# A change to a kernel

A Trainium2 kernel in raw Bass. Each change is traced through the code before it is run; then its result is given, and at the end why.

## The inputs

From the reference program:

~~~python
D_MODEL = 1024
BATCH = 1
SEQ = 256
DEPTH = 2
D_MIX = D_MODEL
HG_HEADS = 4
HG_DK = 128
HG_DV = 128
HG_W = HG_HEADS * HG_DV
HG_CHUNK = 64
NSA_HEADS = 8
NSA_KV_HEADS = 2
NSA_DH = 64
NSA_G = NSA_HEADS // NSA_KV_HEADS
NSA_W = NSA_HEADS * NSA_DH
KV_W = NSA_KV_HEADS * NSA_DH
CMP_BLOCK = 32
CMP_STRIDE = 16
CMP_HIDDEN = 128
SLC_BLOCK = 64
SLC_TOPK = 16
SLC_Q_BLOCK = 64
WINDOW = 512
Q_BLOCK = 128
FORCE_SCORE = 1e4
ROPE_THETA = 500000.0
ROPE_DIM = NSA_DH // 4
PLE_DIM = 256
RMS_EPS = 1e-6
IN_SPLITS = (HG_W,) * 5 + (NSA_W,) + (KV_W,) * 6 + (3 * NSA_HEADS, NSA_W)
IN_COLS = 5 * HG_W + NSA_W + 6 * KV_W + 3 * NSA_HEADS + NSA_W
N_EVEN = (DEPTH + 1) // 2
N_ODD = DEPTH // 2
LRU_WIDTH = D_MODEL // 2
LRU_HEADS = 8
LRU_HEAD_DIM = LRU_WIDTH // LRU_HEADS
LRU_CONV = 4
LRU_C = 8.0
LRU_MIN_RAD = 0.9
LRU_MAX_RAD = 0.999
SC_WIDTH = D_MODEL // 2
SC_CONV = 3
EVEN_IN = 2 * LRU_WIDTH + 3 * SC_WIDTH
SGU_WIDTH = D_MODEL // 2
SGU_HEADS = 8
CHUNK = 128
FOX_HEADS = 8
def setup_inputs(seed=0):
    out = dict(first_inputs(seed))
    for name, value in second_inputs(seed + 1).items():
        if name != "x":
            out[name + "_2"] = value
    return out
def setup_inputs(seed=0):
    import zlib
    import numpy as np
    out = dict(_drawn_inputs(seed))
    spreads = {}
    factors = {'hgrn_onorm_g': 4.602,
     'nsa_qnorm_g': 8.0,
     'nsa_knorm_g': 8.0,
     'cmp_pe': 4.902,
     'ple_norm_g': 5.378,
     'lru_ba_2': 8.0,
     'lru_bx_2': 5.257,
     'sgu_norm_2': 5.59,
     'fox_bf_2': 4.945,
     'sgu_b_2': 2.892}
    for name, (base, spread) in spreads.items():
        noise = np.random.default_rng([zlib.crc32(name.encode()), seed]).standard_normal(out[name].shape)
        drawn = base * np.exp(spread * noise) if base else spread * noise
        out[name] = __import__('jax').numpy.asarray(drawn.astype(out[name].dtype))
    for name, factor in factors.items():
        out[name] = (out[name] * factor).astype(out[name].dtype)
    return out
~~~

## The kernel

This version passes the check below. Parts that the changes do not touch are left out, as marked.

~~~python
from contextlib import ExitStack
import numpy as np
import concourse.bass as bass
from concourse import mybir
P = 128
T = 256
NT = T // P
D = 1024
ND = D // P
DEPTH = 2
HALF = 512
NH4 = HALF // P
IN1 = 4376
PLE = 256
FF = 2816
NFF = FF // P
FF_ROUNDS = NFF // 2
# ... lines 18 to 21 left out
SLOTS = 3
PANEL = 2048
# ... lines 24 to 84 left out
NVT = (NVEC + P - 1) // P
# ... lines 86 to 104 left out
def panel_plan():
    loads, load_no, split_no = [], {}, {}
    def put(key, src, c0, n, split=True):
# ... lines 108 to 111 left out
    for block in range(2):
        for l in range(DEPTH):
            for name, src, c0, n in FIRST_PANELS if block == 0 else (EVEN_PANELS, ODD_PANELS)[l]:
                put((name, DEPTH * block + l), src, c0, n, name not in AS_THEY_ARE)
            if block == 1:
                order = [("gate", 0), ("value", 0)]
                for r in range(FF_ROUNDS):
                    order += [("gate", r + 1), ("value", r + 1)] if r + 1 < FF_ROUNDS else []
                    order += [("down", r)]
# ... lines 121 to 123 left out
LOADS, LOAD_NO, SPLIT_NO = panel_plan()
FFN_SLOT = (2, 0, 1)
SPLIT_KEYS = list(SPLIT_NO)
def build(nc, a, out):
    fills = {}
    bank_fills = [0] * 8
    with ExitStack() as ctx:
        def sb(name, cols, dt=F32):
            return ctx.enter_context(nc.sbuf_tensor(name, [P, cols], dt))
        sems = {}
        def sem(name):
            if name not in sems:
                sems[name] = ctx.enter_context(nc.semaphore(name))
            return sems[name]
        PS = ctx.enter_context(nc.psum_tensor("ps", [P, 4096], F32))
        ps = [PS[:, 512 * b:512 * (b + 1)] for b in range(8)]
        psum_full = [sem(f"psum_full{b}") for b in range(8)]
        psum_free = [sem(f"psum_free{b}") for b in range(8)]
        panel_landed = [sem(f"panel_landed{s}") for s in range(SLOTS)]
        high_ready, low_ready = sem("panel_high_ready"), sem("panel_low_ready")
        panel_free = {}
        order_of = {}
        high_from = {}
        split_from = {}
        def v3(t, n, off=0):
# ... lines 149 to 155 stand in the diff
        Y = UW = XF = SQ
        RINV = sb("rinv", T)
        CN = sb("consts", NCONST)
        LM = sb("level_masks", NBLK_LVL * BLK, I32)
        AB = sb("decay_blocks", 8 * BLK)
        VC = sb("vectors", NVT * P)
# ... lines 162 to 166 left out
        SPC = sb("lru_rate", 40)
        W2 = sb("cmp_w2", 256)
        FK = sb("forget_key", 2048)
        FG, KQ = FK[:, 0:1024], FK[:, 1024:2048]
        AD = sb("decay_diag", 1024)
        VH = sb("values_hg", 1024)
        SG = FLV = sb("gate_o", 1024)
        unscaled_at = nc.sbuf_base
        HZ = sb("gate_z", 1024)
# ... lines 176 to 178 left out
        U = nc.alloc_sbuf_tensor_at("unscaled", [P, 4096], F32R, offset=unscaled_at)
# ... lines 180 to 197 left out
        NM = sb("neg_max", 8)
        SM = sb("prob_sums", 8)
# ... lines 200 to 202 left out
        NT16 = sb("head_stats", 16)
        raw, high_slots, low_slots = ([t[:, s * PANEL:(s + 1) * PANEL] for s in range(SLOTS)] for t in (RAW, HI, LO))
        def const(name):
            at, n = CONST_COLS[name]
            return CN[:, at:at + n]
        def vec(name, n=0, m=1):
# ... lines 209 to 214 stand in the diff
        kz = KZ[:, :].rearrange("p (k par g t) -> p k par g t", k=2, par=2, g=2)
        ad = AD[:, :].rearrange("p (h n t) -> p h n t", h=4, n=NT)
        ac = v3(AC, 4)
        vh = v3(VH, NT)
        vt = VT[:, :].rearrange("p (k n d) -> p k n d", k=2, n=NT)
        gates = GT[:, :].rearrange("p (n a) -> p n a", n=NT)
# ... lines 221 to 224 left out
        flevel = {0: FG}
# ... lines 226 to 234 left out
        vrows = v3(QN, 8)
        def panel_size(n):
            name, l, *r = LOADS[n][0]
            return {"kw0": ND * P, "kw1": ND * VG, "ff": ND * 8}.get(name, PANEL)
        def full(eng, name):
            b, k = fills[name]
            eng.wait_ge(psum_full[b], k + 1)
        def free(name):
            return psum_free[fills[name][0]]
        def drained(eng, name):
            b, k = fills[name]
            eng.wait_ge(psum_free[b], k + 1)
# ... lines 247 to 274 left out
        xn_ready = sem("normed_ready")
        yf_ready, yh_ready = sem("mixed_f32_ready"), sem("mixed_high_ready")
        gf_ready, gh_ready = sem("ffn_hidden_f32_ready"), sem("ffn_hidden_high_ready")
# ... lines 278 to 301 left out
        taps_ready, first_back_done = sem("ffn_first_taps_ready"), sem("ffn_second_taps_done")
        silu_ready, act_ready = sem("ffn_silu_ready"), sem("ffn_hidden_ready")
        down_done, half_done = sem("ffn_down_done"), sem("half_by_token_done")
# ... lines 305 to 307 left out
        glu = [v3(t, 4) for t in (SG, HZ)]
        ones, head_ones = const("ones"), const("head_ones")
        ffn_base = {}
        gains = {2 * l: ("norm_g", 8 * l) for l in range(DEPTH)}
        gains.update({2 * DEPTH: ("mix0_norm_2", 0), 2 * DEPTH + 1: ("ffn_norm_2", 0),
                      2 * DEPTH + 2: ("mix1_norm_2", 0), 2 * DEPTH + 3: ("ffn_norm_2", 8)})
        unscaled_no = {n: i for i, n in enumerate(gains)}
# ... lines 315 to 323 stand in the diff
        block = ctx.enter_context(nc.Block())
        @block.tensor
        def _(pe):
            last_done = [None]
            def begin(name, b):
                k = bank_fills[b]
                bank_fills[b] += 1
                fills[name] = (b, k)
                if k > 0:
                    pe.wait_ge(psum_free[b], k)
                return ps[b]
            def done(name, ins):
                order_of[name] = len(order_of)
                ins.then_inc(psum_full[fills[name][0]], 1)
                last_done[0] = name
            next_split = [SLOTS]
            def release(key):
                b, k = fills[last_done[0]]
                freed(key, (psum_full[b], k + 1), order_of[last_done[0]])
            def freed(key, when, place):
                panel_free[key] = when
                while next_split[0] < len(SPLIT_KEYS):
                    q = next_split[0]
                    n = LOAD_NO[SPLIT_KEYS[q]]
                    before, loaded_before = SPLIT_KEYS[q - SLOTS], LOADS[n - SLOTS][0]
# ... lines 349 to 354 left out
            def landed(key):
                n = LOAD_NO[key]
                pe.wait_ge(panel_landed[n % SLOTS], 16 * (n // SLOTS + 1))
# ... lines 358 to 368 left out
            def chunk(dst, w, col, mixed=None, normed=None):
                for k in range(ND):
                    if mixed is not None:
                        pe.wait_ge(y_ready, 4 * mixed + k // 2 + 1)
                    if normed is not None:
                        pe.wait_ge(xn_ready, 8 * normed + k + 1)
                    ins = product3(dst, [t[:, k, col:col + P] for t in w], (xh3[:, k, :], xl3[:, k, :]),
                                   k == 0, k == ND - 1)
                return ins
# ... lines 378 to 395 left out
            def first_two(names, b, keys, nidx, sum_bank=0, sum_at=None):
                x = [(uh[k], ul[k]) if nidx in gains else (xh3[:, k, :], xl3[:, k, :]) for k in range(ND)]
                for i in range(2):
                    if names:
                        begin(names[i], b[i])
                    split(keys[i])
                    for k in range(ND):
                        if sum_at == (i, k):
                            folded_sum(nidx, sum_bank)
                        if i == 0 and nidx in gains:
                            pe.wait_ge(u_ready, 8 * unscaled_no[nidx] + k + 1)
                        elif i == 0:
                            pe.wait_ge(xn_ready, 8 * nidx + k + 1)
                        for j in range(2):
                            ins = product3(ps[b[i]][:, j * T:(j + 1) * T],
                                           [t[:, k, j * P:(j + 1) * P] for t in parts(keys[i])],
                                           x[k], k == 0 and j == 0, True, skip_group_check=True)
                    if names:
                        done(names[i], ins)
                        release(keys[i])
                    else:
                        ins.then_inc(psum_full[b[i]], 1)
# ... lines 418 to 520 left out
            for l in range(DEPTH):
# ... lines 522 to 750 left out
                def output_rows(g, ks):
# ... lines 752 to 755 left out
                    for j in range(2):
                        for k in ks:
                            pe.wait_ge(y_ready, 4 * l + k // 2 + 1)
                            ins = product3(ps[b][:, j * T:(j + 1) * T], [t[:, k, j * P:(j + 1) * P] for t in parts(key)],
                                           (xh3[:, k, :], xl3[:, k, :]), k == 0 and j == 0, True,
                                           skip_group_check=True)
# ... lines 762 to 810 left out
            for l in range(DEPTH):
                L = DEPTH + l
                todo = noting(L)
                if l == 0:
                    def panels(*names):
                        for name, b in names:
                            for g in range(2):
                                two_chunks(f"{name}{g}", b + g, (f"{name}{g}", L),
                                           normed=nidx if (name, g) == ("ga", 0) else None)
# ... lines 820 to 833 left out
                else:
# ... lines 835 to 888 left out
                    def output_rows(g, ks):
# ... lines 890 to 893 left out
                        for j in range(2):
                            for k in ks:
                                pe.wait_ge(y_ready, 4 * L + k // 2 + 1)
                                ins = product3(ps[b][:, j * T:(j + 1) * T], [t[:, k, j * P:(j + 1) * P] for t in parts(key)],
                                               (xh3[:, k, :], xl3[:, k, :]), k == 0 and j == 0, True,
                                               skip_group_check=True)
# ... lines 900 to 926 left out
                    normed_last[nidx] = "fv1"
                nidx += 1
                if l == 0:
                    output(f"wm_{l}_", L)
                else:
# ... lines 932 to 947 stand in the diff
                    if close:
                        slot = (q0 + 2 + 3 * (FF_ROUNDS - 1)) % SLOTS
                        pe.wait_ge(low_ready, q0 + 3 * FF_ROUNDS)
                    else:
                        pe.wait_ge(low_ready, i * 6 + (q0 + 3 * par + 5))
                    pe.wait_ge(act_ready, 2 * i + (par + 1 + FF_ROUNDS * l))
                    w = [v3(t[slot], 2) for t in (high_slots, low_slots)]
                    for g in range(4):
                        if first:
                            begin(f"down{g}_{l}", 4 + g)
                        for j in range(2):
                            c = slice((2 * g + j) * P, (2 * g + j + 1) * P)
                            for k in range(2):
                                ins = product3(ps[4 + g][:, j * T:(j + 1) * T], [w[i][:, k, c] for i in range(2)],
                                               (gh3[par][:, k, :], gl3[par][:, k, :]),
                                               first and j == 0 and k == 0, True,
                                               skip_group_check=True)
                        if close:
                            done(f"down{g}_{l}", ins)
                            if g == 3:
                                release(("down", l, FF_ROUNDS - 1))
                            if g > 1 and l == DEPTH - 1:
# ... lines 970 to 997 stand in the diff
                if l == DEPTH - 1:
                    norm_sum(nidx, 0, (2,))
            norm_sum(nidx, 0, (3,))
            for g in range(4):
                n, c0 = g % 2, 4 * (g // 2)
# ... lines 1003 to 1009 left out
        def _(act):
# ... lines 1011 to 1015 left out
            def f(dst, src, func, **kw):
                return nc.scalar.activation(dst, src, func, **kw)
            def copy_out(name, dst, src):
                full(act, name)
                nc.scalar.copy(dst, src).then_inc(free(name), 1)
            def high_part(n, slot, size=PANEL, when=None, landed=None):
                if landed is None:
                    landed = 16 * (n // SLOTS + 1)
                act.wait_ge(panel_landed[n % SLOTS], landed)
                if when is not None:
                    act.wait_ge(*when)
                nc.scalar.copy(high_slots[slot][:, 0:size], raw[n % SLOTS][:, 0:size]).then_inc(high_ready, 1)
            next_high = [0]
            def split_high(place, most=len(SPLIT_KEYS)):
                while next_high[0] < most:
                    q = next_high[0]
                    key = SPLIT_KEYS[q]
                    if q >= SLOTS and split_from.get(q, 1 << 30) > place or len(key) == 3 and \
                            key not in (("gate", key[1], 0), ("value", key[1], 0)):
                        break
                    n = LOAD_NO[key]
                    high_part(n, q % SLOTS, panel_size(n), panel_free[SPLIT_KEYS[q - SLOTS]] if q >= SLOTS else None)
                    high_from[q] = place
                    next_high[0] += 1
            def split_after(name):
                split_high(order_of[name])
            def input_high(nidx):
                for c in range(ND):
                    act.wait_ge(xf_ready, 8 * nidx + c + 1)
                    nc.scalar.copy(xh3[:, c, :], xf3[:, c, :]).then_inc(xh_ready, 1)
            def mixed_high(m, names, quarters=range(4)):
                for g in quarters:
# ... lines 1048 to 1051 left out
                    nc.scalar.copy(XH[:, g * 512:(g + 1) * 512], Y[:, g * 512:(g + 1) * 512]).then_inc(yh_ready, 1)
            def log_exp():
                nc.scalar.preload_act_table_set(LOG_EXP)
            def unscaled_high(nidx, g):
                for c in (2 * g, 2 * g + 1):
                    f(uh[c], h3[:, c, :], ACT.Identity, scale=vec(gains[nidx][0], gains[nidx][1] + c)).then_inc(uh_ready, 1)
# ... lines 1058 to 1069 left out
            def norm(nidx):
                full(act, f"ms{nidx}")
                f(RINV[:, :], bank(f"ms{nidx}")[:, 0:T], ACT.Ln, bias=EPSC[:, 0:1],
                  scale=1.0 / D).then_inc(free(f"ms{nidx}"), 1)
                drained(act, f"ms{nidx}")
                f(RINV[:, :], RINV[:, :], ACT.Exp, scale=-0.5).then_inc(rinv_ready, 1)
                if nidx < 4 * DEPTH:
                    input_high(nidx)
            def head_rinv(names, dst, width, n):
                for j, name in enumerate(names):
                    full(act, name)
                    w = n // len(names)
                    f(dst[:, j * w:(j + 1) * w], bank(name)[:, 0:w], ACT.Ln, bias=EPSC[:, 0:1],
                      scale=1.0 / width).then_inc(free(name), 1)
                drained(act, names[-1])
                return f(dst, dst, ACT.Exp, scale=-0.5)
            def exps(tag, u, pidx):
# ... lines 1087 to 1090 left out
                for r in range(2):
                    name = f"{tag}S{r}_{u}"
                    for n in range(NT):
                        i = 2 * n + r
                        ins = f(probs[bb][n][:, r, :], bank(name)[:, n * P:n * P + (n + 1) * P], ACT.Exp,
                                bias=NM[:, 4 * bb + i:4 * bb + i + 1], accum_out=SM[:, 4 * bb + i:4 * bb + i + 1])
# ... lines 1097 to 1121 left out
            for l in range(DEPTH):
# ... lines 1123 to 1128 left out
                for g in range(2):
# ... lines 1130 to 1132 left out
                    f(FG[:, s], FG[:, s], ACT.Sigmoid).then_inc(forget_gate_ready, 1)
# ... lines 1134 to 1149 left out
                for place, step, *arg in agenda[l]:
                    if step == "copy" and arg[0] in tanh_dest:
# ... lines 1152 to 1156 left out
                        f(tanh_dest[arg[0]], dest[arg[0]], ACT.Tanh, scale=0.5).then_inc(gate_tanh_ready, 1)
# ... lines 1158 to 1177 left out
                    elif step == "gates":
# ... lines 1179 to 1182 left out
                        f(gates, src[:, :, P:152], ACT.Exp, scale=-1.0).then_inc(free(name), 1)
# ... lines 1184 to 1189 left out
                    elif step == "hidden":
                        full(act, f"hid_{l}")
                        f(SS[:, 0:64], bank(f"hid_{l}")[:, 0:64], ACT.Exp, scale=-1.0).then_inc(hid_exp_ready, 1)
# ... lines 1193 to 1231 left out
                    elif step == "gate_tanh":
                        drained(act, f"hgo0_{l}")
                        drained(act, f"hgo1_{l}")
                        f(SG[:, :], SG[:, :], ACT.Tanh, scale=0.5).then_inc(sig_ready, 1)
# ... lines 1236 to 1267 left out
            for l in range(DEPTH):
                if l == 0:
# ... lines 1270 to 1299 left out
                    for c in range(4):
                        ins = f(QR[:, c * T:(c + 1) * T], HZ[:, c * T:(c + 1) * T], ACT.Tanh,
                                scale=SPC[:, 4 + c:5 + c])
# ... lines 1303 to 1325 left out
                else:
                    squares(nidx, lambda g: drained(act, f"down{g}_0"))
# ... lines 1328 to 1332 left out
                    for g in range(2):
# ... lines 1334 to 1336 left out
                        nc.scalar.copy(kz[64:128, g, 1, :, :], src[64:128]).then_inc(free(f"fk{g}"), 1)
# ... lines 1338 to 1340 left out
                    f(SS[0:8, :], SS[0:8, :], ACT.Ln, bias=EPSC[0:8, 1:2]).then_inc(act_part, 1)
                    split_after("fl")
                    for place, step, *arg in agenda[DEPTH + l]:
# ... lines 1344 to 1361 left out
                        elif step == "zg_norm":
                            log_exp()
                            act.wait_ge(dve_part, 4)
                            link(f(NT16[:, :], NT16[:, :], ACT.Ln, bias=EPSC[:, 0:1], scale=1.0 / 64))
                            f(NT16[:, :], NT16[:, :], ACT.Exp, scale=-0.5).then_inc(act_part, 1)
# ... lines 1367 to 1371 left out
                        split_high(place)
# ... lines 1373 to 1378 left out
                up0 = ffn_base[l]
                w0, b0 = VEC_AT["ffn_conv_w_2"] + l * 3 * 2 * NFF, VEC_AT["ffn_conv_b_2"] + l * 2 * NFF
                n0, q0 = LOAD_NO[("gate", l, 0)], SPLIT_NO[("gate", l, 0)]
                def ffn_high(kind, par, i, when):
                    n = n0 + 3 * par + 2 + kind
                    high_part(n, (q0 + FFN_SLOT[kind]) % SLOTS, when=when, landed=i * 32 + 16 * (n // SLOTS + 1))
# ... lines 1385 to 1445 stand in the diff
            for g in range(4):
                if g % 2 == 0:
                    copy_out(f"out{g}", FK[:, g * 512:(g + 1) * 512], bank(f"out{g}")[:, :])
            for g in range(4):
                n, c0 = g % 2, 512 * (g // 2)
# ... lines 1451 to 1456 left out
        def _(dve):
            steps = [0]
            V = nc.vector
            def step(ins):
                steps[0] += 1
                ins.then_inc(dve_step, 1)
            def settle():
                dve.wait_ge(dve_step, steps[0])
            def link(ins):
                step(ins)
                settle()
            def wide(col, shape):
                return col.to_broadcast(shape)
            def normed(nidx, gain, g0):
# ... lines 1471 to 1473 left out
                def chunk_low(c):
                    dve.wait_ge(xh_ready, 8 * nidx + c + 1)
                    V.tensor_tensor(xl3[:, c, :], xf3[:, c, :], xh3[:, c, :].bitcast(F32),
                                    ALU.subtract).then_inc(xn_ready, 1)
# ... lines 1478 to 1484 left out
            def unscaled_low(nidx, g):
                for c in (2 * g, 2 * g + 1):
                    dve.wait_ge(uh_ready, 8 * unscaled_no[nidx] + c + 1)
                    V.scalar_tensor_tensor(ul[c], h3[:, c, :], vec(gains[nidx][0], gains[nidx][1] + c),
                                           uh[c].bitcast(F32), ALU.mult, ALU.subtract).then_inc(u_ready, 1)
            def scaled(dst, src, factor=None):
                dst, src = (t.rearrange("p (j t) -> p j t", j=2) for t in (dst, src))
                rinv = RINV[:, :].unsqueeze(1).to_broadcast([P, 2, T])
                if factor is None:
                    return V.tensor_tensor(dst, src, rinv, ALU.mult)
                return V.scalar_tensor_tensor(dst, src, factor, rinv, ALU.mult, ALU.mult)
            def scale_out(name, dst, factor=None):
                full(dve, name)
                scaled(dst, bank(name)[:, :], factor).then_inc(free(name), 1)
            def mixed_low(m, i):
                s = slice(i * 512, (i + 1) * 512)
                dve.wait_ge(yh_ready, 4 * m + i + 1)
                V.tensor_tensor(XL[:, s], Y[:, s], XH[:, s].bitcast(F32), ALU.subtract).then_inc(y_ready, 1)
            def low_part(n, slot, count, size=PANEL):
                dve.wait_ge(high_ready, count)
                V.tensor_tensor(low_slots[slot][:, 0:size], raw[n % SLOTS][:, 0:size], high_slots[slot][:, 0:size].bitcast(F32),
                                ALU.subtract).then_inc(low_ready, 1)
# ... lines 1507 to 1515 left out
            def row_max(tag, u, pidx):
# ... lines 1517 to 1520 left out
                both = PS[:, 512 * b:512 * (b + 2)].rearrange("p (r s) -> p r s", r=2)
# ... lines 1522 to 1547 left out
            def add_quarter(name, g):
                full(dve, name)
                s = slice(g * 512, (g + 1) * 512)
                V.tensor_tensor(H[:, s], H[:, s], bank(name)[:, :], ALU.add).then_inc(free(name), 1)
# ... lines 1552 to 1632 left out
            for l in range(DEPTH):
# ... lines 1634 to 1649 left out
                def level(n, g):
# ... lines 1651 to 1673 left out
                    if n == 0:
                        settle()
                        V.tensor_tensor(q, q, FG[:, g * 512:(g + 1) * 512], ALU.mult).then_inc(level_ready, 1)
# ... lines 1677 to 1695 left out
                for place, kind, *arg in agenda[l]:
# ... lines 1697 to 1765 left out
                    elif kind == "cmp_softmax":
# ... lines 1767 to 1774 left out
                        V.tensor_tensor(s4, by_tile("cmp_neg"),
                                        bank(name)[:, 0:256].rearrange("p (n h c) -> p n h c", n=NT, h=8),
                                        ALU.add).then_inc(free(name), 1)
                        drained(dve, name)
                        link(V.tensor_reduce(r2, s3, AX_X, ALU.max))
                        V.tensor_tensor(s3, s3, r2.unsqueeze(2).to_broadcast([P, 16, 16]),
                                        ALU.subtract).then_inc(cmp_shift_ready, 1)
# ... lines 1782 to 1835 left out
                for g in range(4):
# ... lines 1837 to 1840 left out
                    V.tensor_tensor(H[:, s], H[:, s], Y[:, s], ALU.add).then_inc(h_ready, 1)
# ... lines 1842 to 1850 left out
            for l in range(DEPTH):
                if l == 0:
                    split_after(f"pg3_{DEPTH - 1}")
                    normed(nidx, "mix0_norm_2", 0)
                    def taps(name, g, src, dst, wname, n):
                        for back in range(1, n):
                            for j in range(2):
                                c = 2 * g + j
                                d = dst[:, c * T + back:(c + 1) * T]
                                ins = V.scalar_tensor_tensor(d, src(j)[:, 0:T - back],
                                                             vec(wname, 4 * (n - 1 - back) + c), d,
                                                             ALU.mult, ALU.add)
                                if back < n - 1 or j == 0:
                                    step(ins)
                            settle()
                        return ins
# ... lines 1867 to 1901 left out
                    for g in range(2):
                        drained(dve, f"cp{g}")
                        full(dve, f"vb{g}")
                        V.tensor_tensor(QP[:, g * 512:(g + 1) * 512], bank(f"vb{g}")[:, :],
                                        KQ[:, g * 512:(g + 1) * 512], ALU.mult).then_inc(free(f"vb{g}"), 1)
# ... lines 1907 to 1921 left out
                else:
# ... lines 1923 to 1930 left out
                    V.tensor_scalar(SC[0:8, :], bank("fl")[0:8, 0:T], BF[0:8, 0:1], None,
                                    ALU.add).then_inc(free("fl"), 1)
# ... lines 1933 to 1945 left out
                    for place, kind, *arg in agenda[DEPTH + l]:
# ... lines 1947 to 1950 left out
                        elif kind == "zg":
                            dve.wait_ge(act_part, 6)
                            V.tensor_reduce(NT16[:, :], NZ[:, :].rearrange("p (q d) -> p q d", d=64), AX_X,
                                            ALU.add).then_inc(dve_part, 1)
# ... lines 1955 to 1967 left out
                        elif kind in ("sg0", "sg1"):
# ... lines 1969 to 1972 left out
                            for j in range(2):
                                c = 2 * g + j
                                ins = V.scalar_tensor_tensor(
                                    v3(HZ, 4)[:, c, :].rearrange("p (n t) -> p n t", n=NT),
                                    bank(kind)[:, j * T:(j + 1) * T].rearrange("p (n t) -> p n t", n=NT),
                                    vec("sgu_norm_2", c), v3(AC, 4)[:, c:c + 1, :].to_broadcast([P, NT, P]),
                                    ALU.mult, ALU.add)
                            ins.then_inc(free(kind), 1)
                            if g == 1:
                                drained(dve, "sg1")
                                drained(dve, "zu1")
                                for i in range(2):
                                    s = slice(i * 512, (i + 1) * 512)
# ... lines 1986 to 2000 left out
                    add_odd_output(nidx)
                split_after(f"wm_{l}_3")
                w0 = VEC_AT["ffn_conv_w_2"] + l * 3 * 2 * NFF
                n0, q0, up0 = LOAD_NO[("gate", l, 0)], SPLIT_NO[("gate", l, 0)], ffn_base[l]
                def ffn_low(kind, par, i):
                    low_part(n0 + 3 * par + 2 + kind, (q0 + FFN_SLOT[kind]) % SLOTS, 6 * i + (q0 + 3 * par + 3 + kind))
# ... lines 2007 to 2071 stand in the diff
            normed(nidx, "final_norm_2", 0)
            for g in (1, 3):
                full(dve, f"out{g}")
                V.tensor_copy(FK[:, g * 512:(g + 1) * 512], bank(f"out{g}")[:, :]).then_inc(free(f"out{g}"), 1)
        @block.gpsimd
        def _(pool):
# ... lines 2078 to 2080 left out
        def _(sp):
            def slot_empty(n):
                if n >= SLOTS:
                    key = LOADS[n - SLOTS][0]
# ... lines 2085 to 2088 left out
            def load_panel(n):
                (name, l, *r), src, c0, cols = LOADS[n]
                slot_empty(n)
                w = {"gate": "ffn_up_2", "value": "ffn_up_2", "down": "ffn_down_2"}.get(src, src)
# ... lines 2093 to 2095 left out
                elif src in ("gate", "value"):
                    c0 = r[0] * T + (FF if src == "value" else 0)
                elif src == "down":
                    w, c0, cols = w[r[0] * T:(r[0] + 1) * T], 0, D
                nk = w.shape[0] // P
                sp.dma_start(raw[n % SLOTS][:, 0:nk * cols].rearrange("p (k n) -> p k n", k=nk),
                             w[:, c0:c0 + cols].rearrange("(k p) n -> p k n", p=P)).then_inc(panel_landed[n % SLOTS], 16)
# ... lines 2103 to 2114 left out
            def ffn(l):
                n0, q0 = LOAD_NO[("gate", l, 0)], SPLIT_NO[("gate", l, 0)]
                def round_loads(par, i):
                    for kind in range(3):
                        n = n0 + 3 * par + 2 + kind
                        sp.wait_ge(low_ready, 6 * i + (q0 + 3 * par + kind))
# ... lines 2121 to 2127 left out
                        sp.dma_start(dst, src).then_inc(panel_landed[n % SLOTS], 16)
# ... lines 2129 to 2134 left out
            for n, (key, *_) in enumerate(LOADS):
# ... lines 2136 to 2138 left out
                if name == "cmp0":
                    if l > 0:
                        b, k = fills[f"vc_{l - 1}"]
                        sp.wait_ge(psum_full[b], k + 1)
# ... lines 2143 to 2175 left out
    for name, value in [(n, inputs[n]) for n in _INS] + [("const_table", table), ("mask_table", masks)]:
# ... lines 2177 to 2183 left out
~~~

## The check

Each version is built for the chip and then run in the instruction-level simulator with its race detector on. The run must end, and the outputs must be finite and agree with the reference within bounds. A version can fail by a data race, a semaphore race, a deadlock, NaN or inf, wrong values, a read of memory that it has not written, or a refusal by the build. The simulator fills memory that was never written with NaN and refuses most reads of bytes that still belong to an earlier tile. The race detector takes semaphore waits and drains, with what follows from them, as order. Queue order serves between TensorE's matmuls and transposes, except in the row-tile case below; on another engine it does not order a compute instruction's write after an earlier compute instruction's read, whatever the distance. It also counts as data races, when nothing orders them, two engines on one PSUM bank and 32-partition quadrant, reads included; two matmuls from different row tiles of one tiling mode into one bank and quadrant; and two Pool instructions in which different Q7 cores both read or both write the same 16 partitions, the cores being counted from each operand's start partition. A wait on an engine's compute instruction covers its earlier compute instructions. Most reads of SBUF or PSUM bytes last written under another tensor's name are refused, padding included.

## Change 1, to the kernel above

~~~diff
--- before.py
+++ after.py
@@ -149,7 +149,8 @@
             w = t.shape[1] - off
             return t[:, off:off + w].rearrange("p (n w) -> p n w", n=n)
         H = sb("residual", ND * T)
-        XH, XL = sb("input_high", ND * T, F32R), sb("input_low", ND * T, F32R)
+        XP = sb("input_parts", 2 * ND * T, F32R)
+        XH, XL = XP[:, 0:ND * T], XP[:, ND * T:2 * ND * T]
         SQ = sb("squares", ND * T)
         RAW = sb("panels", SLOTS * PANEL)
         HI, LO = sb("panels_high", SLOTS * PANEL, F32R), sb("panels_low", SLOTS * PANEL, F32R)
@@ -209,6 +210,7 @@
             at = VEC_AT[name] + n
             return VC[:, at:at + m]
         h3, xf3, sq3, xh3, xl3 = (v3(t, ND) for t in (H, XF, SQ, XH, XL))
+        x_parts = XP[:, :].rearrange("p (s c t) -> p s c t", s=2, c=ND)
         ident = const("ident")
         K2 = PB[:, 0:1024].rearrange("p (kv g t) -> p kv g t", kv=2, g=2)
         M2 = PT[:, 0:1024].rearrange("p (kv jj g c) -> p kv jj g c", kv=2, jj=16, g=2)
@@ -315,9 +317,13 @@
         uh_ready, u_ready = sem("unscaled_high_ready"), sem("unscaled_ready")
         forget_gate_ready = sem("hg_forget_sigmoid_ready")
         lru_conv_ready = sem("lru_conv_ready")
-        first_taps_done, gate_taps_ready = sem("ffn_first_taps_done"), sem("ffn_last_gate_taps_ready")
+        gate_taps_done, value_taps_done = sem("ffn_gate_taps_done"), sem("ffn_value_taps_done")
+        gate_taps_ready = sem("ffn_last_gate_taps_ready")
         ul, uh = ([U[:, (s * ND + c) * T:(s * ND + c + 1) * T] for c in range(ND)] for s in range(2))
-        first_up = v3(KQ, 4)
+        sums = [v3(t, 4) for t in (KQ, FG)]
+        up_halves = [PS[:, 1024 * h:1024 * (h + 1)].rearrange("p (j s t) -> p j s t", j=2, s=2) for h in range(2)]
+        half_out = sem("ffn_half_copied")
+        N_HALVES = 2 * FF_ROUNDS - 3
         GH, GL = sb("ffn_hidden_high", 1024, F32R), sb("ffn_hidden_low", 1024, F32R)
         hidden = [v3(VH[:, par * 512:(par + 1) * 512], 2) for par in range(2)]
         gh3, gl3 = ([v3(t[:, par * 512:(par + 1) * 512], 2) for par in range(2)] for t in (GH, GL))
@@ -932,16 +938,28 @@
                     two_chunks(f"wm_{l}_3", out_banks[3], ("wo3", L))
                 ffn_base[l] = up0 = [bank_fills[b] for b in range(4)]
                 q0 = SPLIT_NO[("gate", l, 0)]
-                def up(par, i, normed=None):
+                def up(par, i, first=False, last=False):
                     for half in range(2):
-                        b = 2 * par + half
-                        pe.wait_ge(psum_free[b], i + up0[b])
+                        b = 2 * half
+                        pe.wait_ge(psum_free[b], i * 2 + (par + up0[b]))
+                        if first:
+                            pe.wait_ge(psum_free[b + 1], up0[b + 1])
                         pe.wait_ge(low_ready, i * 6 + (q0 + 3 * par + half))
                         slot = (q0 + FFN_SLOT[half]) % SLOTS
                         w = [v3(t[slot], ND) for t in (high_slots, low_slots)]
                         for j in range(2):
-                            ins = chunk(ps[b][:, j * T:(j + 1) * T], w, j * P, None,
-                                        normed if (half, j) == (0, 0) else None)
+                            if last and half == 1:
+                                ins = chunk(ps[b][:, j * T:(j + 1) * T], w, j * P)
+                                continue
+                            both = ps[b + j].rearrange("p (s t) -> p s t", s=2)
+                            for k in range(ND):
+                                if first and (half, j) == (0, 0):
+                                    pe.wait_ge(xn_ready, 8 * nidx + k + 1)
+                                w_high, w_low = (t[:, k, j * P:(j + 1) * P] for t in w)
+                                pe.matmul(both[:, 0, :], w_low, xh3[:, k, :], start=(k == 0), stop=True,
+                                          skip_group_check=True)
+                                ins = pe.matmul(both, w_high, x_parts[:, :, k, :], start=False, stop=True,
+                                                skip_group_check=True)
                         ins.then_inc(psum_full[b], 1)
                 def down(par, i, close=False, first=False):
                     slot = (q0 + FFN_SLOT[2]) % SLOTS
@@ -970,28 +988,30 @@
                                 norm_sum(nidx + 1, 0, (g - 2,))
                     if not close:
                         ins.then_inc(down_done, 1)
-                for b in range(2):
+                for b in (0, 2):
                     pe.wait_ge(psum_free[b], up0[b])
-                first_two(None, (0, 1), [("gate", l, 0), ("value", l, 0)], nidx, 7, (0, 5) if l == 0 else (1, 1))
-                up(1, 0, normed=nidx)
+                first_two(None, (0, 2), [("gate", l, 0), ("value", l, 0)], nidx, 7, (0, 5) if l == 0 else (1, 1))
+                up(1, 0, first=True)
                 down(0, 0, first=True)
                 with pe.Fori(1, FF_ROUNDS // 2) as i:
                     up(0, i)
                     down(1, i - 1)
                     up(1, i)
                     down(0, i)
-                up(0, FF_ROUNDS // 2)
-                for b in range(4):
-                    bank_fills[b] += FF_ROUNDS // 2 + (b < 2)
+                up(0, FF_ROUNDS // 2, last=True)
+                for b in (0, 2):
+                    bank_fills[b] += FF_ROUNDS
                 last_up = f"ffn_up{l}"
-                fills[last_up] = (1, bank_fills[1] - 1)
+                fills[last_up] = (2, bank_fills[2] - 1)
                 order_of[last_up] = len(order_of)
                 for r in range(FF_ROUNDS):
-                    for b, kind in ((0, "gate"), (1, "value")):
+                    for b, kind in ((0, "gate"), (2, "value")):
                         freed((kind, l, r), (psum_full[b], bank_fills[b]), order_of[last_up])
                 down(1, FF_ROUNDS // 2 - 1)
                 for r in range(FF_ROUNDS - 1):
                     freed(("down", l, r), (down_done, (FF_ROUNDS - 1) * (l + 1)), order_of[last_up])
+                for b in (0, 2):
+                    pe.wait_ge(psum_free[b], bank_fills[b])
                 down(0, FF_ROUNDS // 2, close=True)
                 normed_last[nidx] = last_up
                 nidx += 1
@@ -1385,61 +1405,69 @@
                 ffn_high(0, 0, 0, panel_free[SPLIT_KEYS[q0 - 1]])
                 norm(nidx)
                 nidx += 1
-                def rounds(par, i, first=False, last=False):
-                    gate, value = 2 * par, 2 * par + 1
-                    unscaled = first and par == 0
-                    if not last:
-                        if not unscaled:
-                            ffn_high(0, par, i, (psum_full[gate], i + (up0[gate] + 1)))
-                        ffn_high(1, par, i, (psum_full[0], up0[0] + 1) if first and par == 0
-                                 else (psum_full[value], i + (up0[value] + 1)))
-                    else:
-                        n = LOAD_NO[("down", l, FF_ROUNDS - 1)]
-                        high_part(n, (q0 + n - n0) % SLOTS, when=(psum_full[0], up0[0] + FF_ROUNDS // 2 + 1))
-                    if unscaled:
-                        for b in range(2):
-                            act.wait_ge(psum_free[b], up0[b] + 1)
-                    elif last:
-                        act.wait_ge(psum_full[gate], i + (up0[gate] + 1))
-                    else:
-                        for b in (gate, value):
-                            act.wait_ge(psum_full[b], i + (up0[b] + 1))
-                    if not (first and l == 0):
-                        act.wait_ge(gh_ready, 2 * i + (par - 1) + FF_ROUNDS * l if not first else FF_ROUNDS * l)
+                def taps(par, i, half, src):
+                    for j in range(2):
+                        c = 2 * half + j
+                        m = i * 4 + (2 * par + j + half * NFF)
+                        ins = f(glu[par][:, c, :], src[:, j, :], ACT.Identity,
+                                scale=VC[:, bass.ds(m + (w0 + 2 * 2 * NFF), 1)],
+                                bias=VC[:, bass.ds(m + b0, 1)])
+                    return ins
+                def first_round():
+                    ffn_high(1, 0, 0, (psum_full[0], up0[0] + 1))
+                    for b in (0, 2):
+                        act.wait_ge(psum_free[b], up0[b] + 1)
+                    if l > 0:
+                        act.wait_ge(gh_ready, FF_ROUNDS * l)
                     for half in range(2):
-                        if last and half == 1:
-                            ins.then_inc(gate_taps_ready, 1)
-                            act.wait_ge(psum_free[gate], i + (up0[gate] + 1))
-                            f(glu[par][:, 0:2, :], glu[par][:, 0:2, :], ACT.Silu).then_inc(silu_ready, 1)
-                            act.wait_ge(psum_full[value], i + (up0[value] + 1))
-                        for j in range(2):
-                            c = 2 * half + j
-                            m = i * 4 + (2 * par + j + half * NFF)
-                            src = first_up[:, c, :] if unscaled else ps[2 * par + half][:, j * T:(j + 1) * T]
-                            ins = f(glu[par][:, c, :], src, ACT.Identity,
-                                    scale=VC[:, bass.ds(m + (w0 + 2 * 2 * NFF), 1)],
-                                    bias=VC[:, bass.ds(m + b0, 1)])
+                        ins = taps(0, 0, half, sums[0][:, 2 * half:2 * half + 2, :])
                     ins.then_inc(taps_ready, 1)
-                    if not last:
-                        ffn_high(2, par, i, (psum_full[1], up0[1] + 1) if first and par == 0
-                                 else (down_done, 2 * i + (par + (FF_ROUNDS - 1) * l)))
-                    if last:
-                        next_high[0] = q0 + 3 * FF_ROUNDS
-                        split_high(order_of[f"ffn_up{l}"], min(q0 + 3 * FF_ROUNDS + 1, len(SPLIT_KEYS)))
-                    else:
-                        if unscaled:
-                            act.wait_ge(first_taps_done, 2 * l + 1)
-                        else:
-                            act.wait_ge(psum_free[gate], i + (up0[gate] + 1))
-                        f(glu[par][:, 0:2, :], glu[par][:, 0:2, :], ACT.Silu).then_inc(silu_ready, 1)
+                    ffn_high(2, 0, 0, (psum_full[2], up0[2] + 1))
+                def rounds(par, i):
+                    act.wait_ge(gh_ready, i * 2 + (par - 1 + FF_ROUNDS * l))
+                    for half in range(2):
+                        s = slice(2 * half, 2 * half + 2)
+                        full_at = i * 2 + (par + up0[2 * half] + 1)
+                        act.wait_ge(psum_full[2 * half], full_at)
+                        nc.scalar.copy(sums[par][:, s, :], up_halves[half][:, :, 0, :]).then_inc(half_out, 1)
+                        ffn_high(half, par, i, None)
+                    for half in range(2):
+                        act.wait_ge(psum_free[2 * half], i * 2 + (par + up0[2 * half] + 1))
+                        ins = taps(par, i, half, sums[par][:, 2 * half:2 * half + 2, :])
+                    ins.then_inc(taps_ready, 1)
+                    ffn_high(2, par, i, (down_done, 2 * i + (par + (FF_ROUNDS - 1) * l)))
+                def last_round(i):
+                    act.wait_ge(gh_ready, FF_ROUNDS * (l + 1) - 1)
+                    act.wait_ge(psum_full[0], up0[0] + FF_ROUNDS)
+                    nc.scalar.copy(sums[0][:, 0:2, :], up_halves[0][:, :, 0, :]).then_inc(half_out, 1)
+                    act.wait_ge(psum_free[0], up0[0] + FF_ROUNDS)
+                    taps(0, i, 0, sums[0][:, 0:2, :]).then_inc(gate_taps_ready, 1)
+                    n = LOAD_NO[("down", l, FF_ROUNDS - 1)]
+                    high_part(n, (q0 + n - n0) % SLOTS)
+                    silu(0, i)
+                    act.wait_ge(psum_full[2], up0[2] + FF_ROUNDS)
+                    taps(0, i, 1, v3(ps[2], 2)).then_inc(taps_ready, 1)
+                    next_high[0] = q0 + 3 * FF_ROUNDS
+                    split_high(order_of[f"ffn_up{l}"], min(q0 + 3 * FF_ROUNDS + 1, len(SPLIT_KEYS)))
+                def silu(par, i):
+                    act.wait_ge(gate_taps_done, 2 * i + (par + 1 + FF_ROUNDS * l))
+                    f(glu[par][:, 0:2, :], glu[par][:, 0:2, :], ACT.Silu).then_inc(silu_ready, 1)
+                def hidden_high(par, i):
                     act.wait_ge(gf_ready, 2 * i + (par + 1 + FF_ROUNDS * l))
                     nc.scalar.copy(gh3[par], hidden[par]).then_inc(gh_ready, 1)
-                rounds(0, 0, first=True)
-                rounds(1, 0, first=True)
+                first_round()
+                silu(0, 0)
+                hidden_high(0, 0)
+                rounds(1, 0)
+                silu(1, 0)
+                hidden_high(1, 0)
                 with act.Fori(1, FF_ROUNDS // 2) as i:
-                    rounds(0, i)
-                    rounds(1, i)
-                rounds(0, FF_ROUNDS // 2, last=True)
+                    for par in range(2):
+                        rounds(par, i)
+                        silu(par, i)
+                        hidden_high(par, i)
+                last_round(FF_ROUNDS // 2)
+                hidden_high(0, FF_ROUNDS // 2)
                 split_after(f"ffn_up{l}")
             squares(nidx, lambda g: drained(act, f"down{g}_1"))
             norm(nidx)
@@ -2007,65 +2035,80 @@
                 ffn_low(0, 0, 0)
                 normed(nidx, "ffn_norm_2", 8 * l)
                 nidx += 1
-                def rounds(par, i, first=False, last=False):
-                    if first:
-                        for b in range(2):
-                            dve.wait_ge(psum_full[b], up0[b] + 1)
-                            scaled(KQ[:, b * 512:(b + 1) * 512], ps[b]).then_inc(psum_free[b], 1)
-                    if not last:
-                        if not first:
-                            ffn_low(0, par, i)
-                        ffn_low(1, par, i)
-                    else:
-                        n = LOAD_NO[("down", l, FF_ROUNDS - 1)]
-                        low_part(n, (q0 + n - n0) % SLOTS, q0 + 3 * FF_ROUNDS)
-                    if last:
-                        dve.wait_ge(gate_taps_ready, l + 1)
-                        for back in (1, 2):
-                            for j in range(2):
-                                m = i * 4 + (2 * par + j)
-                                d = glu[par][:, j, back:T]
-                                ins = V.scalar_tensor_tensor(
-                                    d, ps[2 * par][:, j * T:(j + 1) * T - back],
-                                    VC[:, bass.ds(m + (w0 + (2 - back) * 2 * NFF), 1)], d, ALU.mult, ALU.add)
-                                if back == 1:
-                                    step(ins)
-                            if back == 1:
-                                settle()
-                        ins.then_inc(psum_free[2 * par], 1)
+                def add_half(par, i, half):
+                    dve.wait_ge(half_out, 4 * i + (2 * par + half - 1 + N_HALVES * l))
+                    s = sums[par][:, 2 * half:2 * half + 2, :]
+                    V.tensor_tensor(s, s, up_halves[half][:, :, 1, :], ALU.add).then_inc(psum_free[2 * half], 1)
+                def tap(par, i, half, j, back, src):
+                    m = i * 4 + (2 * par + j + half * NFF)
+                    d = glu[par][:, 2 * half + j, back:T]
+                    return V.scalar_tensor_tensor(d, src[:, j, 0:T - back],
+                                                  VC[:, bass.ds(m + (w0 + (2 - back) * 2 * NFF), 1)], d,
+                                                  ALU.mult, ALU.add)
+                def back_taps(par, i):
+                    src = [sums[par][:, 2 * half:2 * half + 2, :] for half in range(2)]
                     dve.wait_ge(taps_ready, 2 * i + (par + 1 + FF_ROUNDS * l))
-                    for back in (1, 2):
-                        if back == 2:
-                            dve.wait_ge(first_back_done, 2 * i + (par + 1 + FF_ROUNDS * l))
-                        for half in (1,) if last else range(2):
-                            for j in range(2):
-                                m = i * 4 + (2 * par + j + half * NFF)
-                                d = glu[par][:, 2 * half + j, back:T]
-                                src = first_up[:, 2 * half + j, :] if first else ps[2 * par + half][:, j * T:(j + 1) * T]
-                                ins = V.scalar_tensor_tensor(
-                                    d, src[:, 0:T - back],
-                                    VC[:, bass.ds(m + (w0 + (2 - back) * 2 * NFF), 1)], d, ALU.mult, ALU.add)
-                            if back == 2:
-                                ins.then_inc(first_taps_done if first else psum_free[2 * par + half], 1)
-                        if back == 1:
-                            ins.then_inc(first_back_done, 1)
-                    if not last:
-                        ffn_low(2, par, i)
-                    if first:
-                        dve.wait_ge(first_taps_done, 2 * l + 2)
-                    else:
-                        dve.wait_ge(psum_free[2 * par + 1], i + (up0[2 * par + 1] + 1))
-                    dve.wait_ge(silu_ready, 2 * i + (par + 1 + FF_ROUNDS * l))
+                    for half in range(2):
+                        for j in range(2):
+                            ins = tap(par, i, half, j, 1, src[half])
+                    ins.then_inc(first_back_done, 1)
+                    dve.wait_ge(first_back_done, 2 * i + (par + 1 + (FF_ROUNDS - 1) * l))
+                    for half in range(2):
+                        for j in range(2):
+                            ins = tap(par, i, half, j, 2, src[half])
+                        ins.then_inc((gate_taps_done, value_taps_done)[half], 1)
+                def hidden_low(par, i):
+                    r = 2 * i + (par + 1 + FF_ROUNDS * l)
+                    dve.wait_ge(value_taps_done, 2 * i + (par + 1 + (FF_ROUNDS - 1) * l))
+                    dve.wait_ge(silu_ready, r)
                     V.tensor_tensor(hidden[par], glu[par][:, 0:2, :], glu[par][:, 2:4, :],
                                     ALU.mult).then_inc(gf_ready, 1)
-                    dve.wait_ge(gh_ready, 2 * i + (par + 1 + FF_ROUNDS * l))
+                    dve.wait_ge(gh_ready, r)
                     V.tensor_tensor(gl3[par], hidden[par], gh3[par].bitcast(F32), ALU.subtract).then_inc(act_ready, 1)
-                rounds(0, 0, first=True)
+                def first_round():
+                    for half in range(2):
+                        dve.wait_ge(psum_full[2 * half], up0[2 * half] + 1)
+                        scaled(KQ[:, half * 512:(half + 1) * 512], ps[2 * half]).then_inc(psum_free[2 * half], 1)
+                    ffn_low(1, 0, 0)
+                    back_taps(0, 0)
+                    ffn_low(2, 0, 0)
+                    hidden_low(0, 0)
+                def rounds(par, i):
+                    for half in range(2):
+                        add_half(par, i, half)
+                        ffn_low(half, par, i)
+                    back_taps(par, i)
+                    ffn_low(2, par, i)
+                    hidden_low(par, i)
+                def last_round(i):
+                    add_half(0, i, 0)
+                    dve.wait_ge(gate_taps_ready, l + 1)
+                    for j in range(2):
+                        step(tap(0, i, 0, j, 1, sums[0][:, 0:2, :]))
+                    settle()
+                    for j in range(2):
+                        ins = tap(0, i, 0, j, 2, sums[0][:, 0:2, :])
+                    ins.then_inc(gate_taps_done, 1)
+                    n = LOAD_NO[("down", l, FF_ROUNDS - 1)]
+                    low_part(n, (q0 + n - n0) % SLOTS, q0 + 3 * FF_ROUNDS)
+                    dve.wait_ge(taps_ready, FF_ROUNDS * (l + 1))
+                    for j in range(2):
+                        step(tap(0, i, 1, j, 1, v3(ps[2], 2)))
+                    settle()
+                    step(tap(0, i, 1, 0, 2, v3(ps[2], 2)))
+                    tap(0, i, 1, 1, 2, v3(ps[2], 2)).then_inc(psum_free[2], 1)
+                    settle()
+                    dve.wait_ge(psum_free[2], up0[2] + FF_ROUNDS)
+                    dve.wait_ge(silu_ready, FF_ROUNDS * (l + 1))
+                    V.tensor_tensor(hidden[0], glu[0][:, 0:2, :], glu[0][:, 2:4, :], ALU.mult).then_inc(gf_ready, 1)
+                    dve.wait_ge(gh_ready, FF_ROUNDS * (l + 1))
+                    V.tensor_tensor(gl3[0], hidden[0], gh3[0].bitcast(F32), ALU.subtract).then_inc(act_ready, 1)
+                first_round()
                 rounds(1, 0)
                 with dve.Fori(1, FF_ROUNDS // 2) as i:
                     rounds(0, i)
                     rounds(1, i)
-                rounds(0, FF_ROUNDS // 2, last=True)
+                last_round(FF_ROUNDS // 2)
                 next_low[0] = q0 + 3 * FF_ROUNDS
                 split_after(f"ffn_up{l}")
                 add_out("down", f"_{l}", nidx)
~~~

### Trace

**Step 1. Hunks in order.**
- SBUF: `input_high` and `input_low` become slices of one `input_parts` tensor, `XP`.
- View: `x_parts` is added, `[P, s=2, c=8, t=256]`.
- Names: `first_taps_done` becomes `gate_taps_done` and `value_taps_done`. `sums` (KQ, FG), `up_halves` (banks 0-1 and 2-3), `half_out` and `N_HALVES` are added.
- PE `up`: gate uses banks 0 and 1, value banks 2 and 3, with two matmuls per k. The last value keeps `chunk` in bank 2.
- PE driver: `first_two` uses banks 0 and 2, fill counts change, and two waits come before the closing down.
- ACT: first, middle and last rounds are rewritten, the middle and last with a copy out of PSUM.
- DVE: the same, with `add_half`, `back_taps` and `hidden_low`.

**Step 2. XP and the views.** XP has 4096 columns, equal to the two old tensors, so space does not grow. `XH` and `XL` are now APs. `v3` takes `t.shape[1]` and slices, as it already did for the AP `KQ`. `x_parts[:, :, k, :]` is `[P, 2, 256]` with a step of 2048 elements: s=0 is xh3 chunk k, s=1 is xl3 chunk k. Partitions come from dim 0, and 512 moving columns is the maximum. ACT writes xh and DVE writes xl under the same tensor name. The first gate chunk waits `xn_ready, 8 * nidx + k + 1`, and `up(1, 0, first=True)` precedes `nidx += 1`.

**Step 3. Do the accumulation bits come out right?** At k=0, `w_low` by xh goes to columns 0:256 with start=True, which clears the whole bank's bits. Then `w_high` by both parts runs with start=False. Columns 0:256 have the bit set and add; columns 256:512 have it clear and overwrite. k=1..7 add everywhere. By the Trainium skill's PSUM page `first_mm` clears bits per bank and quadrant, so the right half needs no start of its own. Each j has its own bank, so j=1's start cannot disturb j=0. The sum of halves is w_low·xh + w_high·xh + w_high·xl, the three wanted products. In the last value, j=1's start in bank 2 clears bits after j=0 is complete and leaves the data.

**Step 4. Fill counts.** FF_ROUNDS is 11; round r = 2i+par. `psum_full[0]` gets 1 from `first_two` and 10 from `up`, 11 in all; `psum_full[2]` the same. `psum_free[0]` gets 1 (`scaled`), 9 (rounds 1..9), 1 (last): 11. `psum_free[2]` gets 1, 9 and 1 from the last value tap: 11. `bank_fills[b] += FF_ROUNDS` agrees. `up` waits up0+1 at r=1, up0+5 at r=5 and up0+10 at r=10, each the drain of r-1. Banks 1 and 3 gain no counts; their earlier users are covered by `psum_free[b + 1], up0[b + 1]`.

**Step 5. half_out.** Increments per layer: 2·9+1 = 19 = N_HALVES. Waits are 2r+half-1+19l: r=1 gives 1 and 2, r=5 gives 9 and 10, r=10 gives 19. In layer 1, r=1 waits for 20. Each matches its own copy.

**Step 6. Other counters.** `taps_ready` rises 1+9+1 = 11 per layer, waited at r+1+11l. `first_back_done` and `value_taps_done` rise 10 per layer, waited at r+1+10l. `gate_taps_done` rises 11, waited at r+1+11l. `silu_ready`, `gf_ready`, `gh_ready` and `act_ready` rise 11. For l=0, r=1, `act.wait_ge(gh_ready, 0)` is met at once.

**Step 7. Can two engines meet in one PSUM bank?** ACT copies s=0 of banks 0 and 1 after `psum_full[0]`. DVE reads s=1 only after `half_out`. PE rewrites after `psum_free[0]`, which DVE raises after its read, hence after ACT's. While DVE reads banks 0-1, ACT may read banks 2-3, and PE may be in banks 2-3 only before `psum_full[2]`. At the end, ACT's value taps read bank 2, DVE reads it after `taps_ready`, and PE's `pe.wait_ge(psum_free[b], bank_fills[b])` guards the norm sum in bank 0. `add_half` has one PSUM input and one SBUF input, which is legal.

**Step 8. sums hazards.** Is sums[par] overwritten while round r-2 still reads it? ACT issued `hidden_high` for r-2 after `gf_ready` r-1. DVE raised that after waiting `value_taps_done`, so its taps are complete; ACT's own tap reads are covered by `taps_ready` before them. In-place `add_half` is followed by ACT's wait on `psum_free`, ACT's taps, and DVE's wait on `taps_ready`, so DVE's own read-after-write is covered.

FG is newly written in round 1. ACT has by then waited `gf_ready` from round 0 and `psum_full[0]` of round 1, covering all earlier DVE and PE work, including readers in the left-out layer code. Whether a value must survive in FG across the FFN is decided in left-out lines; the printed output copies write FK afresh. KQ and FG lie in `forget_key`, below `unscaled_at`, so U does not alias them.

**Step 9. glu, hidden and tap order.** ACT writes glu with Identity over all T. DVE's back=1 taps follow `taps_ready`, back=2 follows its own `first_back_done`, Silu follows `gate_taps_done`, and the product follows `value_taps_done` and `silu_ready`. glu[1] is HZ, inside U: PE's reads of U end in `first_two`, before round 1's `psum_full[0]`. In the last round, `step` and `settle` separate the taps, and the product follows the `psum_free[2]` wait.

Is gh3[0] free at r=10, where ACT has no new down_done wait? It was read by down(8), issued before up(10), so `psum_full[0] >= up0+11` covers it. Middle rounds have `down_done` r+10l.

**Step 10. Weight slots.** In round r, `ffn_high(0, ..., None)` writes gate r+1 over gate r. The removed `when` is replaced by `act.wait_ge(psum_full[2 * half], full_at)` just above; value likewise. Down r waits for down r-1. At r=0, value 1 takes gate 0's slot after `psum_full[0]`, and down 0 takes value 0's after `psum_full[2]`. The last down is q0+32, in gate 10's slot, after `psum_full[0]` up0+11. `low_ready` still counts kinds 0, 1, 2 in order, so the loads' waits hold.

**Step 11. Is there a cycle at the end?** ACT: copy, wait for free[0], gate taps, high part, wait `gate_taps_done`, Silu, wait full[2], value taps. DVE: add, wait gate taps, taps, low part, wait `taps_ready`. Each wait is met by something issued earlier. PE's added wait on `psum_free[2]` needs DVE's value taps, which need full[2], already issued, and no closing down. `split_high` for q0+33 takes value 10's slot, freed by `(psum_full[2], ...)`. In the middle, down(r) needs act_ready r+1, and neither ACT nor DVE needs up(r+1) for it.

`first_two` now needs bank 2 drained instead of bank 1; that drain comes earlier and does not depend on the FFN.

**Step 12. Weighing.** No fault was found. The riskiest new access is the start=False matmul into the never-started right half of each bank; it is closed by the preceding `start=(k == 0)` matmul clearing the whole bank. Next is FG's reuse, ordered by `gf_ready` and `psum_full[0]`, with some residue in left-out lines. The forecast is that the version passes.

Verdict before the run: it passes the check (chance of passing: 84 in 100).

### Result

The version passed the check. It also gave the right result on a Trainium2 chip.

## Why change 1 passed

A near version deadlocked:

~~~text
DeadlockException: Deadlock detected!
simulate(): machine quiescent with 12 timeline(s) still parked — deadlock:
  Core 0: DVE waits for an instruction of its own.
  The program has branches, so an instruction said to be still to come may never run.
  Core 0: DVE is stuck at I-10476 (TensorScalarPtr, kernel.py:2045): ffn_second_taps_done (Sem180) is 11 and must be >= 12. DVE I-10499 (TensorScalarPtr, kernel.py:2045) would add 1, but comes 15 instructions after this wait, on the same engine; 2 more instructions would add to it.
[cut]
~~~

From that version to this one:

~~~diff
--- before.py
+++ after.py
@@ -2053,5 +2053,5 @@
                             ins = tap(par, i, half, j, 1, src[half])
                     ins.then_inc(first_back_done, 1)
-                    dve.wait_ge(first_back_done, 2 * i + (par + 1 + FF_ROUNDS * l))
+                    dve.wait_ge(first_back_done, 2 * i + (par + 1 + (FF_ROUNDS - 1) * l))
                     for half in range(2):
                         for j in range(2):
@@ -2060,5 +2060,5 @@
                 def hidden_low(par, i):
                     r = 2 * i + (par + 1 + FF_ROUNDS * l)
-                    dve.wait_ge(value_taps_done, r)
+                    dve.wait_ge(value_taps_done, 2 * i + (par + 1 + (FF_ROUNDS - 1) * l))
                     dve.wait_ge(silu_ready, r)
                     V.tensor_tensor(hidden[par], glu[par][:, 0:2, :], glu[par][:, 2:4, :],
~~~

The change gives the last round its own code, so the round counters no longer all rise equally often. `back_taps` alone raises `first_back_done` and `value_taps_done`. It runs for rounds 0 to 9, while `last_round` does its taps with `step` and `settle`. Both therefore rise 10 times a layer, while `taps_ready`, `silu_ready` and `gh_ready` rise 11 times. `dve.wait_ge(first_back_done, 2 * i + (par + 1 + (FF_ROUNDS - 1) * l))` has the right base: in layer 1, round 0 it asks for 11, which is 10 + 1.

The near version used `FF_ROUNDS * l` and asked for 12. Its message says the same: `ffn_second_taps_done` is 11 and must be >= 12, and the instruction that would add 1 comes after the wait on the same engine. The in-order DVE cannot reach it. In layer 0 both bases are 0, so only layer 1 shows the fault.

The second corrected line, on `value_taps_done`, has the same miscount. It would likely have stopped DVE next (not run alone).

The rule comes from the code: a wait's per-layer base must equal the increments per layer. The banks hold because DVE's `add_half` follows ACT's `half_out`, and PE refills only after `psum_free`. The unstarted half holds by the PSUM rule that `first_mm` clears the whole bank's bits on the quadrants it writes.

The trace in hindsight. The forecast was right. Step 6 decided it: it counted `first_back_done` and `value_taps_done` at 10 per layer against waits of r+1+10l, exactly where the near version hung. A recount agrees with steps 4 and 5: 11 fills of banks 0 and 2, and 19 `half_out` increments per layer. Step 12 ranked the `start=False` write first and did not name the counter bases as a leading risk. Step 8 left FG's survival across the FFN to left-out lines, and step 11 took the earlier drain of bank 2 from code not printed. The pass settles both for this check, and the chip gave the right result.

To carry over. When the last round of a loop is split into its own code, count for each semaphore which rounds still raise it in one layer, and check that every wait's per-layer base is that count. Test the second layer, since the first has base 0.
